# Transformer layer with two-branch attention and a top-4 mixture of experts

A Trainium2 kernel in raw Bass, and a series of changes to it. Each change is traced through the code, then its result is given.

Five engine programs run side by side and are ordered only by semaphores: the sync queue streams weights, the PE multiplies and transposes, the scalar and vector engines move results out of PSUM. After attention and routing, a loop of `n_passes` times `E` = 32 trips handles one expert per trip, with up to `CAP` = 64 tokens each. The vector engine builds the masks `pick` and `spread`, the PE gathers tokens, runs the gate, up and down products, and ACT copies the expert's result from `bank(DOWN)` into `y_half`. `add_to_tokens` adds that result to the sums in banks 4 to 7 one trip later, with `spreadT` as the scatter matrix, and once more after the loops. By the Trainium skill's page "TensorE: Matmul & The Clock Gate", matmuls complete in program order and VectorE's queue is strict FIFO, so one count on a late instruction can stand for earlier ones on that engine.

## The inputs

The reference program's inputs, by name, type and shape:

~~~text
x: float32 [1, 256, 1024]
norm_mix: float32 [1, 1024]
w_in: float32 [1, 1024, 5888]
b_in: float32 [1, 5888]
sinks: float32 [1, 16]
rel_bias: float32 [32, 28]
w_branch_a: float32 [1, 1024, 1024]
w_branch_b: float32 [1, 256, 1024]
w_out: float32 [1, 1024, 1024]
norm_ffn: float32 [1, 1024]
router_w: float32 [1, 1024, 32]
router_b: float32 [1, 32]
w_gate: float32 [1, 32, 1024, 1024]
b_gate: float32 [1, 32, 1024]
w_up: float32 [1, 32, 1024, 1024]
b_up: float32 [1, 32, 1024]
w_down: float32 [1, 32, 1024, 1024]
b_down: float32 [1, 32, 1024]
norm_final: float32 [1024]
~~~

## The kernel

This version passes the check below. Parts that the changes do not touch are left out, as marked.

~~~python
from contextlib import ExitStack
import numpy as np
import concourse.bass as bass
from concourse import mybir
F32 = mybir.dt.float32
I32 = mybir.dt.int32
ALU = mybir.AluOpType
ACT = mybir.ActivationFunctionType
AX = mybir.AxisListType
P = 128
BANK = 512
S, D = 256, 1024
TT = S // P
KC = D // P
DH = 64
QA, KVA = 16, 4
HB, NG = 4, 3
DILATION = (1, 4, 16)
B_HALF = 64
A_HALF = 128
NU = QA + HB * NG
BUCKETS, MAX_DISTANCE = 32, 1024
E, TOPK = 32, 4
CAP = 64
PASSES = S // CAP
FAR = 1000.0
LIMIT, ALPHA, EPS, NEG = 7.0, 1.702, 1e-5, -1e30
SCALE = DH ** -0.5
T_QA, T_KA, T_VA, T_QB, T_KB, T_VB, T_GA, T_GB, T_END = np.cumsum(
    [0, QA * DH, KVA * DH, KVA * DH, HB * NG * DH, HB * NG * DH, HB * NG * DH, D, D]) // P
W_BLOCK = 512
IN_WIDTH = int(T_END) * P
N_BLOCKS = -(-IN_WIDTH // W_BLOCK)
SLOT = 2 * D
SLOTS = 12
RING = SLOTS * SLOT // (KC * W_BLOCK)
QUADS = KC // 2
def t5_buckets(rel):
    half = BUCKETS // 2
    exact = half // 2
    n = np.abs(rel)
    large = exact + (np.log(np.maximum(n, 1) / exact) / np.log(MAX_DISTANCE / exact) * (half - exact)).astype(np.int32)
    return (np.where(rel > 0, half, 0) + np.where(n < exact, n, np.minimum(large, half - 1))).astype(np.int32)
# ... lines 44 to 71 left out
def build(nc, io, out, scratch):
# ... lines 73 to 75 left out
    def jobs_through(b):
        return sum(j[0] <= b for j in jobs)
# ... lines 78 to 81 left out
    GA_N = QA // 2
    ctx = ExitStack()
    front = ExitStack()
    def sb(name, shape, dt=F32, where=ctx):
        return where.enter_context(nc.sbuf_tensor(name, shape, dt))
    def sem(name):
        return ctx.enter_context(nc.semaphore(name))
    with ctx:
        psum = ctx.enter_context(nc.psum_tensor("psum", [P, 8 * BANK], F32))
        def bank(i, n=1):
            return psum[:, i * BANK:(i + n) * BANK]
        ring = sb("ring", [P, SLOTS * SLOT])
        square = sb("square_sb", [P, 4, P])
# ... lines 95 to 99 left out
        def fb(name, shape):
            return sb(name, shape, F32, front)
# ... lines 102 to 112 left out
        BIAS_RING = 4
# ... lines 114 to 138 left out
        router_row = sb("router_row", [1, E])
        down_bias = sb("down_bias", [E, D])
        logits = sb("logits", [P, TT, E])
        top8 = sb("top8", [P, TT, 8])
# ... lines 143 to 146 left out
        few = sb("few", [P, 16])
        weightT = sb("weightT", [E, S])
        rank = sb("rank", [P, TT, PASSES * E + 1])
        passes = sb("passes", [1, 1], I32)
# ... lines 151 to 159 left out
        hidden = sb("hidden", [P, KC, CAP])
        y_half = sb("y_half", [P, BANK])
        squares = h2T[:, :, :].rearrange("p (t c) s -> p t (c s)", t=TT)
        x_in, square_in, rows_in, table_in, gu_bias_in, sinks_in = (sem(n) for n in (
# ... lines 164 to 181 left out
        moe_in, h2_done, h2T_up, h2T_done, logits_up, shift_done, exp_done = (sem(n) for n in (
            "moe_in", "h2_done", "h2T_up", "h2T_done", "logits_up", "shift_done", "exp_done"))
        chosen_done, rank_up, passes_done, weight_done, weightT_up, weightT_done, zeroed = (sem(n) for n in (
            "chosen_done", "rank_up", "passes_done", "weight_done", "weightT_up", "weightT_done", "zeroed"))
        gate_in = [sem(f"gate_in{i}") for i in range(QUADS)]
        up_in = [sem(f"up_in{i}") for i in range(QUADS)]
        down_in = [sem(f"down_in{i}") for i in range(QUADS)]
        gu_used, down_used = sem("gu_used"), sem("down_used")
        pick_done, spread_done, gather_up, xT_done, spreadT_up, spreadT_done = (sem(n) for n in (
            "pick_done", "spread_done", "gather_up", "xT_done", "spreadT_up", "spreadT_done"))
        gu_left, gu_right, guT_up, guT_done, gate_done, sig_done, up_done, gated_done, hidden_done, y_copied = (
            sem(n) for n in ("gu_left", "gu_right", "guT_up", "guT_done", "gate_done", "sig_done", "up_done",
                             "gated_done", "hidden_done", "y_copied"))
        y_up, result_done, y_out = sem("y_up"), sem("result_done"), sem("y_out")
        block = ctx.enter_context(nc.Block())
        def ring_block(b):
            at = (b % RING) * 2 * SLOT
            return ring[:, at:at + KC * W_BLOCK].rearrange("p (c n) -> p c n", c=KC)
        def ring_slot(s, n=1):
            return ring[:, s * SLOT:(s + n) * SLOT].rearrange("p (c n) -> p c n", n=D)
        WA, WB, WOUT = 0, 4, 8
# ... lines 203 to 206 left out
        PROJ, SCORE, TURN, PV = (0, 1), (2, 3), (4, 5), (6, 7)
        GU, GATHER, DOWN, Y = 0, 2, 3, 4
        def window(u):
            w = windows[:, u % BIAS_RING, :]
            return bass.AP(w.tensor, w.offset, [list(w.ap[0]), [P, 2], [1, S]])
        @block.sync
        def _(sp):
            sp.dma_start(x_sb[:, :, :], io["x"][0].rearrange("(t p) d -> p t d", p=P)).then_inc(x_in, 16)
            w_in = io["w_in"][0].rearrange("(c p) n -> p c n", p=P)
            for b in range(N_BLOCKS):
                if b >= RING:
                    sp.wait_ge(job_up, jobs_through(b - RING))
                lo, hi = b * W_BLOCK, min((b + 1) * W_BLOCK, IN_WIDTH)
                sp.dma_start(ring_block(b)[:, :, 0:hi - lo], w_in[:, :, lo:hi]).then_inc(block_in[b % RING], 16)
            sp.wait_ge(job_up, jobs_through(N_BLOCKS - RING + 1))
            sp.dma_start(wa, io["w_branch_a"][0].rearrange("(c p) n -> p c n", p=P)).then_inc(wa_in, 16)
            sp.wait_ge(job_up, jobs_through(N_BLOCKS - RING + 2))
            sp.dma_start(wb, io["w_branch_b"][0].rearrange("(c p) n -> p c n", p=P)).then_inc(wb_in, 16)
            sp.wait_ge(job_up, len(jobs))
            sp.dma_start(wout, io["w_out"][0].rearrange("(c p) n -> p c n", p=P)).then_inc(wout_in, 16)
            wg = io["w_gate"][0].rearrange("e (q c p) n -> e q p c n", c=2, p=P)
            wu = io["w_up"][0].rearrange("e (q c p) n -> e q p c n", c=2, p=P)
            wd = io["w_down"][0].rearrange("e (q c p) n -> e q p c n", c=2, p=P)
            def load_expert(e, it):
                for q in range(QUADS):
                    sp.wait_ge(gu_used, it * QUADS + q + 1)
                    sp.dma_start(gate_w[q], wg[bass.ds(e, 1), q].rearrange("o p c n -> (o p) c n")).then_inc(gate_in[q], 16)
                    sp.dma_start(up_w[q], wu[bass.ds(e, 1), q].rearrange("o p c n -> (o p) c n")).then_inc(up_in[q], 16)
                for q in range(QUADS):
                    sp.wait_ge(down_used, it * QUADS + q + 1)
                    sp.dma_start(down_w[q], wd[bass.ds(e, 1), q].rearrange("o p c n -> (o p) c n")).then_inc(down_in[q], 16)
            with sp.Fori(0, E) as e:
                load_expert(e, e)
            sp.wait_ge(passes_done, 1)
            n = sp.value_load(passes[0:1, 0:1], min_val=1, max_val=PASSES)
            with sp.If(n > 1):
                with sp.Fori(1, n) as p:
                    with sp.Fori(0, E) as e:
                        load_expert(e, p * E + e)
            for tt in range(TT):
                sp.wait_ge(result_done, tt + 1)
                sp.dma_start(out[0, tt * P:(tt + 1) * P, :], h2[:, tt, :]).then_inc(y_out, 16)
            sp.wait_ge(y_out, 16 * TT)
        @block.gpsimd
        def _(pool):
            pool.wait_ge(table_out, 16)
            for u, head in enumerate(unit_heads):
                if u >= BIAS_RING:
                    pool.wait_ge(logits_done, u - BIAS_RING + 1)
                src = bass.AP(scratch.tensor, head * 2 * S, [[1, P], [1, 3 * P]])
                pool.dma_start(windows[:, u % BIAS_RING, :], src).then_inc(window_in[u % BIAS_RING], 16)
        @block.scalar
        def _(act):
            def root(k):
                r = stats[:, 8 * k:8 * k + TT]
                act.wait_ge(inverse_done, k + 1)
                nc.scalar.activation(r, r, ACT.Sqrt).then_inc(root_done, 1)
# ... lines 264 to 301 left out
            def copy_turned(n):
                if n >= 2:
                    act.wait_ge(pv_up, n - 1)
                for i, u in enumerate(range(first_unit[n], first_unit[n + 1])):
                    act.wait_ge(turned_up, u + 1)
                    nc.scalar.copy(probsT[:, n % 2, i].rearrange("p a b c -> p (a b c)"),
                                   bank(TURN[u % 2])).then_inc(turned_copied, 1)
# ... lines 309 to 340 left out
            act.dma_start(router_row[:, :], io["router_b"]).then_inc(moe_in, 16)
            act.dma_start(down_bias[:, :], io["b_down"][0]).then_inc(moe_in, 16)
            for tt in range(TT):
                act.wait_ge(x2_done, tt + 1)
# ... lines 345 to 354 left out
            def copy_gathered(it):
                act.wait_ge(gather_up, it + 1)
                nc.scalar.copy(xT[:, :, :].rearrange("p c s -> p (c s)"), bank(GATHER)).then_inc(xT_done, 1)
            act.wait_ge(passes_done, 1)
            n_passes = act.value_load(passes[0:1, 0:1], min_val=1, max_val=PASSES)
            copy_gathered(0)
            with act.Fori(0, n_passes) as p:
                with act.Fori(0, E) as e:
                    it = p * E + e
                    act.wait_ge(gu_used, it * QUADS + 2 * QUADS)
                    nc.scalar.copy(gu[:, 0:BANK], bank(GU)).then_inc(gu_left, 1)
                    copy_gathered(it + 1)
                    act.wait_ge(gate_done, it + 1)
                    nc.scalar.activation(sig[:, :, :], gate_c[:, :, :], ACT.Sigmoid, scale=ALPHA).then_inc(sig_done, 1)
                    act.wait_ge(down_used, it * QUADS + 2 * QUADS)
                    nc.scalar.copy(y_half[:, :], bank(DOWN)).then_inc(y_copied, 1)
            for tt in range(TT):
                act.wait_ge(x2_done, TT + tt + 1)
# ... lines 373 to 376 left out
        def _(pe):
            mm, tr = nc.tensor.matmul, nc.tensor.transpose
            pe.wait_ge(square_in, 16)
            pe.wait_ge(rows_in, 32)
            nr = int(T_END) + KC
            tr(bank(0)[:, 0:nr], rows[:, :], ident[0:nr, 0:nr]).then_inc(columns_up, 1)
            pe.wait_ge(table_in, 48)
            mm(bank(1)[0:NU, :], rel_sb[:, :], onehot[:, :], start=True, stop=True).then_inc(table_up, 1)
            pe.wait_ge(gu_bias_in, 32)
            for c in range(KC):
# ... lines 387 to 397 left out
            def project(j):
# ... lines 399 to 411 left out
                for c in range(KC):
                    if kind == "turned":
                        last = mm(o[:, 0:S], w[:, c, lo:lo + P], hT[:, c, :], start=c == 0, stop=c == KC - 1)
                    else:
                        mm(o[:, 0:n], hT[:, c, t * P:(t + 1) * P], w[:, c, lo:lo + n], start=c == 0, stop=False)
                if kind == "values":
                    r0 = c0 - T_VA * P if c0 < T_QB * P else KVA * DH + c0 - T_VB * P
                    last = mm(o[:, 0:n], ones[0:1, :], value_bias[0:1, r0:r0 + n], start=False, stop=True)
                last.then_inc(job_up, 1)
            pe.wait_ge(hT_done, KC)
# ... lines 422 to 424 left out
            def scores(n):
                kind, heads = groups[n]
                for i, head in enumerate(heads):
# ... lines 428 to 437 left out
                    for iq in range(2):
                        last = mm(bank(SCORE[u % 2])[:, iq * S:(iq + 1) * S], q[:, iq * P:(iq + 1) * P], k,
                                  start=True, stop=True)
                    last.then_inc(scores_up, 1)
            def turn(n):
                pe.wait_ge(exps_done, 4 * (n + 1))
                for i in range(len(groups[n][1])):
                    u = first_unit[n] + i
                    if u >= 2:
                        pe.wait_ge(turned_copied, u - 1)
                    for jt in range(TT):
                        for iq in range(2):
                            at = (jt * 2 + iq) * P
                            last = tr(bank(TURN[u % 2])[:, at:at + P], probs[:, n % 2, i, iq, jt * P:(jt + 1) * P], ident)
                    last.then_inc(turned_up, 1)
            def weigh(n):
# ... lines 454 to 457 left out
                for iq in range(2):
                    if kind == "A":
                        for i, head in enumerate(heads):
                            o = bank(PV[n % 2])[:, (iq * 2 + i) * DH:(iq * 2 + i + 1) * DH]
                            kv = head // (QA // KVA)
                            for jt in range(TT):
                                last = mm(o, probsT[:, n % 2, i, jt, iq, :], va[:, jt, kv * DH:(kv + 1) * DH],
                                          start=jt == 0, stop=jt == TT - 1)
                    else:
                        o = bank(PV[n % 2])[:, iq * 2 * DH:iq * 2 * DH + DH]
                        for g in range(NG):
                            col = (g * HB + n - GA_N) * DH
                            for jt in range(TT):
                                last = mm(o, probsT[:, n % 2, g, jt, iq, :], vb[:, jt, col:col + DH],
                                          start=g == 0 and jt == 0, stop=g == NG - 1 and jt == TT - 1)
                last.then_inc(pv_up, 1)
# ... lines 474 to 490 left out
            for k in range(5):
                for c in ((2 * k, 2 * k + 1)):
                    for tt in range(TT):
                        last = tr(bank(2 + k)[:, (c % 2) * S + tt * P:(c % 2) * S + (tt + 1) * P],
                                  mix[:, tt, c * P:(c + 1) * P], ident)
                last.then_inc(mixT_up, 1)
            pe.wait_ge(wa_in, 16)
            pe.wait_ge(wb_in, 16)
            pe.wait_ge(mixT_done, 5)
            for f in range(KC):
                pe.wait_ge(gate_copied, len(gate_jobs))
                if f >= 2:
                    pe.wait_ge(products_done, f - 1)
                o = bank(PROJ[f % 2])
                for c in range(KC):
                    mm(o[:, 0:S], wa[:, c, f * P:(f + 1) * P], mixT[:, c, :], start=c == 0, stop=c == KC - 1)
                for c in range(2):
                    last = mm(o[:, S:2 * S], wb[:, c, f * P:(f + 1) * P], mixTb[:, c, :], start=c == 0, stop=c == 1)
                last.then_inc(branch_up, 1)
            pe.wait_ge(wout_in, 16)
            for c in range(KC):
                pe.wait_ge(merged_done, c + 1)
                for tt in range(TT):
                    for nb in range(2):
                        last = mm(bank(2 + 2 * tt + nb), mergedT[:, c, tt * P:(tt + 1) * P],
                                  wout[:, c, nb * BANK:(nb + 1) * BANK], start=c == 0, stop=c == KC - 1)
                if c == 0:
                    last.then_inc(gu_used, QUADS)
            last.then_inc(out_up, 1)
            pe.wait_ge(h2_done, TT)
            for k in range(4):
                for c in (2 * k, 2 * k + 1):
                    for tt in range(TT):
                        last = tr(bank(k)[:, (c % 2) * S + tt * P:(c % 2) * S + (tt + 1) * P],
                                  h2[:, tt, c * P:(c + 1) * P], ident)
                        if c == 0 and tt == 0:
                            last.then_inc(down_used, QUADS)
                last.then_inc(h2T_up, 1)
            pe.wait_ge(moe_in, 80)
            pe.wait_ge(h2T_done, 4)
            for tt in range(TT):
                o = bank(4)[:, tt * E:(tt + 1) * E]
                for c in range(KC):
                    mm(o, h2T[:, c, tt * P:(tt + 1) * P], router[:, c, :], start=c == 0, stop=False)
                last = mm(o, ones[0:1, :], router_row[0:1, :], start=False, stop=True)
            last.then_inc(logits_up, 1)
            pe.wait_ge(chosen_done, 1)
            mm(bank(5)[:, 0:E], tri, chosen[:, 0, :], start=True, stop=True)
            mm(bank(5)[:, E:2 * E], ones, chosen[:, 0, :], start=True, stop=False)
            mm(bank(5)[:, E:2 * E], tri, chosen[:, 1, :], start=False, stop=True)
            mm(bank(5)[:, 2 * E:3 * E], ones, chosen[:, 0, :], start=True, stop=False)
            mm(bank(5)[:, 2 * E:3 * E], ones, chosen[:, 1, :], start=False, stop=True).then_inc(rank_up, 1)
            pe.wait_ge(weight_done, 1)
            for tt in range(TT):
                last = tr(bank(6)[0:E, tt * P:(tt + 1) * P], weight[:, tt, :], ident)
            last.then_inc(weightT_up, 1)
            pe.wait_ge(weightT_done, 1)
            for tt in range(TT):
                for nb in range(2):
                    mm(bank(Y + 2 * tt + nb), weightT[:, tt * P:(tt + 1) * P], down_bias[:, nb * BANK:(nb + 1) * BANK],
                       start=True, stop=False, skip_group_check=True)
            def gather(it):
                pe.wait_ge(pick_done, it + 1)
                for c in range(KC):
                    for tt in range(TT):
                        last = mm(bank(GATHER)[:, c * CAP:(c + 1) * CAP], h2[:, tt, c * P:(c + 1) * P], pick[:, tt, :],
                                  start=tt == 0, stop=tt == TT - 1)
                last.then_inc(gather_up, 1)
            def add_to_tokens(inc=None):
                for tt in range(TT):
                    for half in range(2):
                        r = slice(half * CAP, (half + 1) * CAP)
                        last = mm(bank(Y + 2 * tt + half), spreadT[r, tt * P:(tt + 1) * P], y_half[r, :],
                                  start=False, stop=False, skip_group_check=True)
                return last
            pe.wait_ge(passes_done, 1)
            n_passes = pe.value_load(passes[0:1, 0:1], min_val=1, max_val=PASSES)
            pe.wait_ge(zeroed, 2)
            gather(0)
            with pe.Fori(0, n_passes) as p:
                with pe.Fori(0, E) as e:
                    it = p * E + e
                    pe.wait_ge(xT_done, it + 1)
                    for q in range(QUADS):
                        pe.wait_ge(gate_in[q], 16 * it + 16)
                        pe.wait_ge(up_in[q], 16 * it + 16)
                        for c in range(2):
                            k = 2 * q + c
                            for nb in range(2):
                                cols = slice(nb * BANK, (nb + 1) * BANK)
                                mm(bank(GU + nb)[0:CAP, :], xT[:, k, :], gate_w[q][:, c, cols],
                                   start=k == 0, stop=k == KC - 1)
                                last = mm(bank(GU + nb)[CAP:P, :], xT[:, k, :], up_w[q][:, c, cols],
                                          start=k == 0, stop=k == KC - 1)
                        last.then_inc(gu_used, 1)
                    pe.wait_ge(y_copied, it)
                    add_to_tokens()
                    pe.wait_ge(spread_done, it + 1)
                    for tt in range(TT):
                        last = tr(bank(DOWN)[:, tt * P:(tt + 1) * P], spread[:, tt, :], ident)
                    last.then_inc(spreadT_up, 1)
                    gather(it + 1)
                    pe.wait_ge(gu_left, it + 1)
                    pe.wait_ge(gu_right, it + 1)
                    for c in range(KC):
                        last = tr(bank(GU + c // 4)[:, (c % 4) * P:(c % 4 + 1) * P], gu[:, c * P:(c + 1) * P], ident)
                    last.then_inc(guT_up, 1)
                    pe.wait_ge(spreadT_done, it + 1)
                    pe.wait_ge(hidden_done, it + 1)
                    for q in range(QUADS):
                        pe.wait_ge(down_in[q], 16 * it + 16)
                        for c in range(2):
                            k = 2 * q + c
                            for half in range(2):
                                last = mm(bank(DOWN)[half * CAP:(half + 1) * CAP, :], hidden[:, k, :],
                                          down_w[q][:, c, half * BANK:(half + 1) * BANK], start=k == 0, stop=k == KC - 1)
                        last.then_inc(down_used, 1)
            pe.wait_ge(y_copied, n_passes * E)
            add_to_tokens().then_inc(y_up, 1)
        @block.vector
        def _(dve):
            v = nc.vector
            done, roots = [0], [0]
            def step(ins):
                done[0] += 1
                ins.then_inc(vec, 1)
                dve.wait_ge(vec, done[0])
            def inverse_rms(at, n_sumsq):
                dve.wait_ge(sumsq_done, n_sumsq)
                r = stats[:, at:at + TT]
                step(v.tensor_scalar(r, r, 1.0 / D, EPS, ALU.mult, ALU.add))
                v.reciprocal(r, r).then_inc(inverse_done, 1)
                roots[0] += 1
                dve.wait_ge(root_done, roots[0])
            dve.wait_ge(columns_up, 1)
            v.tensor_copy(columns[:, :], bank(0)[:, 0:int(T_END) + KC]).then_inc(columns_done, 1)
            dve.wait_ge(table_up, 1)
            v.tensor_tensor(table[:, :], table[:, :], bank(1)[0:NU, :], ALU.add).then_inc(table_done, 1)
            dve.wait_ge(gu_bias_up, 1)
            v.tensor_copy(gu_bias[:, :, :, :].rearrange("p e c j -> p (c j) e"),
                          bank(7).rearrange("p (k e) -> p k e", e=E)).then_inc(gu_bias_done, 1)
            inverse_rms(0, TT)
            for tt in range(TT):
                v.tensor_scalar(h[:, tt, :], x_sb[:, tt, :], stats[:, tt:tt + 1], None, ALU.mult).then_inc(h_done, 1)
            for c in range(KC):
                if c % 2 == 0:
                    dve.wait_ge(hT_up, c // 2 + 1)
                g = int(T_END) + c
                v.tensor_scalar(hT[:, c, :], bank(2 + c // 2)[:, (c % 2) * S:(c % 2 + 1) * S], columns[:, g:g + 1], None,
                                ALU.mult).then_inc(hT_done, 1)
            dve.wait_ge(qkv_copied, int(T_VA))
            v.tensor_copy(kaT[DH:P, 0::2, :], kaT[0:DH, 0::2, :])
            v.tensor_copy(kaT[0:DH, 1::2, :], kaT[DH:P, 1::2, :]).then_inc(keys_done, 1)
            def copy_gate(j):
                _, _, _, _, t = gate_jobs[j]
                dve.wait_ge(job_up, len(qkv_jobs) + j + 1)
                f = t - int(T_GA)
                v.tensor_scalar(gates[:, f // KC, f % KC, :], bank(PROJ[(len(qkv_jobs) + j) % 2])[:, 0:S],
                                columns[:, t:t + 1], None, ALU.add).then_inc(gate_copied, 1)
            def logits_of(n):
                kind, heads = groups[n]
                if n >= 2:
                    dve.wait_ge(turned_up, first_unit[n - 1])
                for i in range(len(heads)):
                    u = first_unit[n] + i
                    dve.wait_ge(scores_up, u + 1)
                    dve.wait_ge(window_in[u % BIAS_RING], 16 * (u // BIAS_RING + 1))
                    last = v.scalar_tensor_tensor(probs[:, n % 2, i, :, :], bank(SCORE[u % 2]).rearrange(
                        "p (a b) -> p a b", a=2), SCALE, window(u), ALU.mult, ALU.add)
                    last.then_inc(logits_done, 1)
                dve.wait_ge(logits_done, first_unit[n + 1])
                if kind == "A":
                    step(v.tensor_reduce(peak[:, n % 3, :], probs[:, n % 2, 0:2, :, :].rearrange(
                        "p i q s -> p (i q) s"), AX.X, ALU.max))
                    sk = sinks[:, heads[0]:heads[0] + 2].unsqueeze(2).to_broadcast([P, 2, 2])
                    pk = peak[:, n % 3, :].rearrange("p (i q) -> p i q", i=2)
                    step(v.tensor_tensor(pk, pk, sk, ALU.max))
                    v.tensor_scalar(minus_peak[:, n % 3, :], peak[:, n % 3, :], -1.0, None, ALU.mult).then_inc(peaks_done, 1)
                    v.tensor_tensor(sink_exp[:, n % 3, :].rearrange("p (i q) -> p i q", i=2), sk, pk,
                                    ALU.subtract).then_inc(sinks_sub, 1)
                else:
                    step(v.tensor_reduce(peak[:, n % 3, 0:2], probs[:, n % 2, :, :, :].rearrange(
                        "p i q s -> p q i s"), AX.XY, ALU.max))
                    v.tensor_scalar(minus_peak[:, n % 3, 0:2], peak[:, n % 3, 0:2], -1.0, None,
                                    ALU.mult).then_inc(peaks_done, 1)
            def divide(n):
                kind, heads = groups[n]
                d = den[:, n % 3, :]
                dve.wait_ge(exps_done, 4 * (n + 1))
                if kind == "A":
                    dve.wait_ge(sinks_done, n + 1)
                    step(v.tensor_tensor(d, d, sink_exp[:, n % 3, :], ALU.add))
                    step(v.reciprocal(d, d))
                else:
                    step(v.reciprocal(d[:, 0:2], d[:, 0:2]))
                dve.wait_ge(pv_up, n + 1)
                for iq in range(2):
                    if kind == "A":
                        last = v.tensor_tensor(
                            mix[:, iq, heads[0] * DH:(heads[0] + 2) * DH].rearrange("p (i d) -> p i d", i=2),
                            bank(PV[n % 2])[:, iq * 2 * DH:(iq + 1) * 2 * DH].rearrange("p (i d) -> p i d", i=2),
                            d.rearrange("p (i q) -> p i q", i=2)[:, :, iq:iq + 1].to_broadcast([P, 2, DH]), ALU.mult)
                    else:
                        col = D + (n - GA_N) * DH
                        last = v.tensor_scalar(mix[:, iq, col:col + DH], bank(PV[n % 2])[:, iq * 2 * DH:iq * 2 * DH + DH],
                                               d[:, iq:iq + 1], None, ALU.mult)
                last.then_inc(mix_done, 1)
            logits_of(0)
            j = 0
            for n in range(len(groups)):
                if n + 1 < len(groups):
                    logits_of(n + 1)
                for _ in range(2):
                    if j < len(gate_jobs):
                        copy_gate(j)
                        j += 1
                if n >= 1:
                    divide(n - 1)
            divide(len(groups) - 1)
            dve.wait_ge(gates_done, 2)
            for f in range(KC):
                dve.wait_ge(branch_up, f + 1)
                v.tensor_tensor(products[:, f % 2], gates[:, :, f, :], bank(PROJ[f % 2]).rearrange(
                    "p (j s) -> p j s", j=2), ALU.mult).then_inc(products_done, 1)
                dve.wait_ge(products_done, f + 1)
                v.tensor_tensor(mergedT[:, f, :], products[:, f % 2, 0, :], products[:, f % 2, 1, :],
                                ALU.add).then_inc(merged_done, 1)
            dve.wait_ge(out_up, 1)
            for tt in range(TT):
                v.tensor_tensor(x_sb[:, tt, :], x_sb[:, tt, :], bank(2 + 2 * tt, 2), ALU.add).then_inc(x2_done, 1)
            v.memset(y_half[:, :], 0.0).then_inc(zeroed, 1)
            v.memset(spreadT[:, :], 0.0).then_inc(zeroed, 1)
            v.memset(rank[:, :, :], FAR)
            dve.wait_ge(moe_in, 80)
            inverse_rms(8, 2 * TT)
            for tt in range(TT):
                v.scalar_tensor_tensor(h2[:, tt, :], x_sb[:, tt, :], stats[:, 8 + tt:9 + tt], gain_ffn[:, :],
                                       ALU.mult, ALU.mult).then_inc(h2_done, 1)
            dve.wait_ge(logits_up, 1)
            step(v.tensor_copy(logits[:, :, :], bank(4)[:, 0:TT * E].rearrange("p (t e) -> p t e", t=TT)))
            for tt in range(TT):
                step(v.max(top8[:, tt, :], logits[:, tt, :]))
            v.tensor_scalar(few[:, 0:TT], top8[:, :, 0], -1.0, None, ALU.mult).then_inc(shift_done, 1)
            fourth = top8[:, :, TOPK - 1:TOPK].to_broadcast([P, TT, E])
            v.tensor_tensor(chosen[:, :, :], logits[:, :, :], fourth, ALU.is_gt)
            step(v.tensor_tensor(at_edge[:, :, :], logits[:, :, :], fourth, ALU.is_equal))
            step(v.tensor_reduce(few[:, 2:2 + TT], chosen[:, :, :], AX.X, ALU.add))
            step(v.tensor_scalar(few[:, 2:2 + TT], few[:, 2:2 + TT], -1.0, float(TOPK), ALU.mult, ALU.add))
            for tt in range(TT):
                step(v.tensor_tensor_scan(running[:, tt, :], ones[:, 0:E], at_edge[:, tt, :], 0.0, ALU.mult, ALU.add))
                step(v.tensor_scalar(running[:, tt, :], running[:, tt, :], few[:, 2 + tt:3 + tt], None, ALU.is_le))
            step(v.tensor_tensor(at_edge[:, :, :], at_edge[:, :, :], running[:, :, :], ALU.mult))
            v.tensor_tensor(chosen[:, :, :], chosen[:, :, :], at_edge[:, :, :], ALU.add).then_inc(chosen_done, 1)
            dve.wait_ge(chosen_done, 1)
            dve.wait_ge(exp_done, TT)
            step(v.tensor_tensor(weight[:, :, :], weight[:, :, :], chosen[:, :, :], ALU.mult))
            step(v.tensor_reduce(few[:, 4:4 + TT], weight[:, :, :], AX.X, ALU.add))
            step(v.reciprocal(few[:, 4:4 + TT], few[:, 4:4 + TT]))
            v.tensor_tensor(weight[:, :, :], weight[:, :, :], few[:, 4:4 + TT].unsqueeze(2).to_broadcast([P, TT, E]),
                            ALU.mult).then_inc(weight_done, 1)
            dve.wait_ge(rank_up, 1)
            step(v.tensor_scalar(running[:, :, :], chosen[:, :, :], -FAR, FAR, ALU.mult, ALU.add))
            step(v.tensor_tensor(running[:, :, :], running[:, :, :],
                                 bank(5)[:, 0:TT * E].rearrange("p (t e) -> p t e", t=TT), ALU.add))
            for p in range(PASSES):
                step(v.tensor_scalar(rank[:, :, p * E:(p + 1) * E], running[:, :, :], float(-CAP * p), None, ALU.add))
            step(v.tensor_reduce(few[0:1, 8:9], bank(5)[0:1, 2 * E:3 * E], AX.X, ALU.max))
            for p in range(1, PASSES):
                step(v.tensor_scalar(few[0:1, 8 + p:9 + p], few[0:1, 8:9], float(CAP * p), None, ALU.is_gt))
            step(v.tensor_reduce(few[0:1, 12:13], few[0:1, 9:8 + PASSES], AX.X, ALU.add))
            v.tensor_scalar(passes[:, :], few[0:1, 12:13], 1.0, None, ALU.add).then_inc(passes_done, 1)
            dve.wait_ge(weightT_up, 1)
            v.tensor_copy(weightT[:, :], bank(6)[0:E, 0:S]).then_inc(weightT_done, 1)
            def build_pick(it):
                dve.wait_ge(gather_up, it)
                for tt in range(TT):
                    last = v.tensor_scalar(pick[:, tt, :], slots[:, 0:CAP], rank[:, tt, bass.ds(it, 1)], None, ALU.is_equal)
                last.then_inc(pick_done, 1)
            dve.wait_ge(passes_done, 1)
            n_passes = dve.value_load(passes[0:1, 0:1], min_val=1, max_val=PASSES)
            build_pick(0)
            with dve.Fori(0, n_passes) as p:
                with dve.Fori(0, E) as e:
                    it = p * E + e
                    dve.wait_ge(spreadT_up, it)
                    for tt in range(TT):
                        last = v.tensor_scalar(spread[:, tt, :], slots, rank[:, tt, bass.ds(it, 1)],
                                               weight[:, tt, bass.ds(e, 1)], ALU.is_equal, ALU.mult)
                    last.then_inc(spread_done, 1)
                    build_pick(it + 1)
                    dve.wait_ge(gu_used, it * QUADS + 2 * QUADS)
                    v.tensor_copy(gu[:, BANK:D], bank(GU + 1)).then_inc(gu_right, 1)
                    dve.wait_ge(spreadT_up, it + 1)
                    v.tensor_copy(spreadT[:, :], bank(DOWN)[:, 0:S]).then_inc(spreadT_done, 1)
                    dve.wait_ge(guT_up, it + 1)
                    v.tensor_tensor(guT[:, :, :, :].rearrange("p c j s -> p (c j) s"),
                                    bank(GU, 2).rearrange("p (k s) -> p k s", s=CAP),
                                    gu_bias[:, bass.ds(e, 1), :, :].rearrange("p o c j -> p (o c j)").unsqueeze(2)
                                    .to_broadcast([P, 2 * KC, CAP]), ALU.add).then_inc(guT_done, 1)
                    dve.wait_ge(guT_done, it + 1)
                    v.tensor_scalar(gate_c[:, :, :], guT[:, :, 0, :], LIMIT, None, ALU.min).then_inc(gate_done, 1)
                    v.tensor_scalar(up_c[:, :, :], guT[:, :, 1, :], -LIMIT, LIMIT, ALU.max, ALU.min).then_inc(up_done, 1)
                    dve.wait_ge(up_done, it + 1)
                    dve.wait_ge(gate_done, it + 1)
                    v.scalar_tensor_tensor(up_c[:, :, :], up_c[:, :, :], 1.0, gate_c[:, :, :], ALU.add,
                                           ALU.mult).then_inc(gated_done, 1)
                    dve.wait_ge(gated_done, it + 1)
                    dve.wait_ge(sig_done, it + 1)
                    v.tensor_tensor(hidden[:, :, :], up_c[:, :, :], sig[:, :, :], ALU.mult).then_inc(hidden_done, 1)
            dve.wait_ge(y_up, 1)
            for tt in range(TT):
                v.tensor_tensor(x_sb[:, tt, :], x_sb[:, tt, :], bank(Y + 2 * tt, 2), ALU.add).then_inc(x2_done, 1)
            inverse_rms(16, 3 * TT)
            for tt in range(TT):
                v.scalar_tensor_tensor(h2[:, tt, :], x_sb[:, tt, :], stats[:, 16 + tt:17 + tt], gain_final[:, :],
                                       ALU.mult, ALU.mult).then_inc(result_done, 1)
INPUTS = ["x", "norm_mix", "w_in", "b_in", "sinks", "rel_bias", "w_branch_a", "w_branch_b", "w_out", "norm_ffn",
          "router_w", "router_b", "w_gate", "b_gate", "w_up", "b_up", "w_down", "b_down", "norm_final"]
def kernel(**inputs):
    import concourse.bacc as bacc
    from concourse.bass_utils import run_bass_kernel_spmd
    nc = bacc.Bacc("TRN2", target_bir_lowering=False, num_devices=1)
    given = {name: np.ascontiguousarray(inputs[name]) for name in INPUTS}
    given.update(constants())
    arrays, io = {}, {}
    for name, a in given.items():
        arrays[f"in_{name}"] = a
        io[name] = nc.dram_tensor(f"in_{name}", a.shape, mybir.dt.from_np(a.dtype), kind="ExternalInput").ap()
    out = nc.dram_tensor("out", (1, S, D), F32, kind="ExternalOutput").ap()
    scratch = nc.dram_tensor("bias_table", (NU, 2 * S), F32, kind="Internal").ap()
    build(nc, io, out, scratch)
    r = run_bass_kernel_spmd(nc, [arrays], core_ids=[0])
    return r.results[0]["out"]
~~~

## The check

Each version is built for the chip and then run in the instruction-level simulator with its race detector on. The run must end, and the outputs must be finite and agree with the reference within bounds. A version can fail by a data race (a PSUM bank conflict among them), a semaphore race, a deadlock, NaN or inf, wrong values, a read of memory that it has not written, or a refusal by the build. The simulator fills memory that was never written with NaN and refuses most reads of bytes that still belong to an earlier tile.

## Change 1, to the kernel above

~~~diff
--- before.py
+++ after.py
@@ -565,7 +565,7 @@
                 return last
             pe.wait_ge(passes_done, 1)
             n_passes = pe.value_load(passes[0:1, 0:1], min_val=1, max_val=PASSES)
-            pe.wait_ge(zeroed, 2)
+            pe.wait_ge(zeroed, 1)
             gather(0)
             with pe.Fori(0, n_passes) as p:
                 with pe.Fori(0, E) as e:
~~~

The change lowers the PE's wait on `zeroed` before `gather(0)` from 2 to 1, while the two memsets of `y_half` and `spreadT` still increment it once each. Two things are to be checked: whether the memset of `spreadT` is ordered before the first `add_to_tokens` reads it, and whether `zeroed` at 1 ensures that `y_half` is zero before that same read.

The memset of `spreadT` stands directly behind the memset of `y_half` on the vector queue. Far behind both comes the `v.tensor_scalar(passes[:, :], ...)` that increments `passes_done`, with the router and the ranking in between, most of it in `step`, which waits for each instruction. The PE executes `pe.wait_ge(passes_done, 1)` just above the changed wait. The queue is strict FIFO, so the count on this late instruction stands for both memsets. The PE has passed that wait, so `spreadT` is zero before the first read.

`y_half` is cleared by the first of the two memsets, so it gives the first count on `zeroed`, and `passes_done` covers it as well. At `it` = 0 the line `pe.wait_ge(y_copied, it)` asks for 0 and adds nothing. The other writer, ACT's copy, waits for `down_used` at 8. That count needs iteration 0's down matmuls, which follow `add_to_tokens` on the PE. Both operands are zero at the first read.

Verdict: it passes the check.

Result: the version passed the check.

## Change 2, on top of change 1

~~~diff
--- before.py
+++ after.py
@@ -547,8 +547,9 @@
             pe.wait_ge(weightT_done, 1)
             for tt in range(TT):
                 for nb in range(2):
-                    mm(bank(Y + 2 * tt + nb), weightT[:, tt * P:(tt + 1) * P], down_bias[:, nb * BANK:(nb + 1) * BANK],
-                       start=True, stop=False, skip_group_check=True)
+                    last = mm(bank(Y + 2 * tt + nb), weightT[:, tt * P:(tt + 1) * P],
+                              down_bias[:, nb * BANK:(nb + 1) * BANK], start=True, stop=False, skip_group_check=True)
+            last.then_inc(spreadT_up, 1)
             def gather(it):
                 pe.wait_ge(pick_done, it + 1)
                 for c in range(KC):
@@ -583,7 +584,7 @@
                                 last = mm(bank(GU + nb)[CAP:P, :], xT[:, k, :], up_w[q][:, c, cols],
                                           start=k == 0, stop=k == KC - 1)
                         last.then_inc(gu_used, 1)
-                    pe.wait_ge(y_copied, it)
+                    pe.wait_ge(y_copied, it + 1)
                     add_to_tokens()
                     pe.wait_ge(spread_done, it + 1)
                     for tt in range(TT):
@@ -605,7 +606,7 @@
                                 last = mm(bank(DOWN)[half * CAP:(half + 1) * CAP, :], hidden[:, k, :],
                                           down_w[q][:, c, half * BANK:(half + 1) * BANK], start=k == 0, stop=k == KC - 1)
                         last.then_inc(down_used, 1)
-            pe.wait_ge(y_copied, n_passes * E)
+            pe.wait_ge(y_copied, n_passes * E + 1)
             add_to_tokens().then_inc(y_up, 1)
         @block.vector
         def _(dve):
@@ -718,7 +719,7 @@
             dve.wait_ge(out_up, 1)
             for tt in range(TT):
                 v.tensor_tensor(x_sb[:, tt, :], x_sb[:, tt, :], bank(2 + 2 * tt, 2), ALU.add).then_inc(x2_done, 1)
-            v.memset(y_half[:, :], 0.0).then_inc(zeroed, 1)
+            v.memset(y_half[:, :], 0.0).then_inc(y_copied, 1)
             v.memset(spreadT[:, :], 0.0).then_inc(zeroed, 1)
             v.memset(rank[:, :, :], FAR)
             dve.wait_ge(moe_in, 80)
@@ -762,7 +763,6 @@
             dve.wait_ge(weightT_up, 1)
             v.tensor_copy(weightT[:, :], bank(6)[0:E, 0:S]).then_inc(weightT_done, 1)
             def build_pick(it):
-                dve.wait_ge(gather_up, it)
                 for tt in range(TT):
                     last = v.tensor_scalar(pick[:, tt, :], slots[:, 0:CAP], rank[:, tt, bass.ds(it, 1)], None, ALU.is_equal)
                 last.then_inc(pick_done, 1)
@@ -772,15 +772,16 @@
             with dve.Fori(0, n_passes) as p:
                 with dve.Fori(0, E) as e:
                     it = p * E + e
-                    dve.wait_ge(spreadT_up, it)
+                    dve.wait_ge(spreadT_up, it + 1)
                     for tt in range(TT):
                         last = v.tensor_scalar(spread[:, tt, :], slots, rank[:, tt, bass.ds(it, 1)],
                                                weight[:, tt, bass.ds(e, 1)], ALU.is_equal, ALU.mult)
                     last.then_inc(spread_done, 1)
+                    dve.wait_ge(gather_up, it + 1)
                     build_pick(it + 1)
                     dve.wait_ge(gu_used, it * QUADS + 2 * QUADS)
                     v.tensor_copy(gu[:, BANK:D], bank(GU + 1)).then_inc(gu_right, 1)
-                    dve.wait_ge(spreadT_up, it + 1)
+                    dve.wait_ge(spreadT_up, it + 2)
                     v.tensor_copy(spreadT[:, :], bank(DOWN)[:, 0:S]).then_inc(spreadT_done, 1)
                     dve.wait_ge(guT_up, it + 1)
                     v.tensor_tensor(guT[:, :, :, :].rearrange("p c j s -> p (c j) s"),
~~~

The change moves the `y_half` memset's increment from `zeroed` to `y_copied`, adds a `spreadT_up` increment after the bias matmuls, raises the waits on both except the PE's on `zeroed`, and moves the `gather_up` wait out of `build_pick`. Two things are to be checked: whether each `y_copied` wait still names the intended write of `y_half`, and whether each `spreadT_up` wait still names the intended transposes.

`y_copied` gets 1 from the vector memset and 1 per trip from ACT's copy into `y_half`, so copy `k` brings it to `k + 2`. The memset comes first: ACT's first copy needs `down_used` at 8, which the PE reaches only behind its own wait for `y_copied` at 1. Trip `it` thus names the memset at 0 and copy `it - 1` afterwards, and `n_passes * E + 1` names the last copy. `zeroed` keeps one increment, from the `spreadT` memset, against a wait for 1.

`spreadT_up` gets 1 from the last bias matmul, and the transposes of trip `it` bring it to `it + 2`. The wait for `it + 1` above the `spread` writes names the previous trip's transposes, or the bias matmuls at 0. The wait for `it + 2` names this trip's. The bias matmuls wait for `weightT_done`, given earlier on the vector queue, and the PE's waits above it were passed before `weightT_up`, so no circle closes.

`gather(it)` brings `gather_up` to `it + 1`, exactly what the moved wait asks before `build_pick(it + 1)`. The wait dropped for `build_pick(0)` asked for 0.

Verdict: it passes the check.

Result: the version passed the check.

## Change 3, on top of change 2

~~~diff
--- before.py
+++ after.py
@@ -772,7 +772,7 @@
             with dve.Fori(0, n_passes) as p:
                 with dve.Fori(0, E) as e:
                     it = p * E + e
-                    dve.wait_ge(spreadT_up, it + 1)
+                    dve.wait_ge(spreadT_up, it)
                     for tt in range(TT):
                         last = v.tensor_scalar(spread[:, tt, :], slots, rank[:, tt, bass.ds(it, 1)],
                                                weight[:, tt, bass.ds(e, 1)], ALU.is_equal, ALU.mult)
~~~

The change lowers the vector engine's `spreadT_up` wait at the top of the expert loop from `it + 1` to `it`. Two things are to be checked: whether the previous iteration's transposes have finished reading `spread` before it is rewritten, and whether the first iteration may write `spread` without waiting for the increment that follows the bias matmuls.

In trip `it - 1` the PE reads `spread` in two transposes into `bank(DOWN)`, the second of which carries the increment. With 1 from the bias matmuls already counted, those transposes bring `spreadT_up` to `it + 1`. The lowered wait asks only for `it`, a count reached one trip sooner. However, the vector engine has already passed `dve.wait_ge(spreadT_up, it + 2)` in trip `it - 1`, which there means `it + 1`, before its copy into `spreadT`. The next trip's writes of `spread` come behind that wait in the same program, so the reads are over.

At `it` = 0 the wait asks for 0 and passes at once. The bias matmuls read `weightT` and `down_bias` and write banks 4 to 7, so they do not touch `spread`. The loop's transposes read it, and they wait for `spread_done` at 1, which the second write gives. The lower wait still asks for 2 in that trip, so the bias increment alone cannot pass for the transposes.

Verdict: it passes the check.

Result: the version passed the check.

## Change 4, on top of change 2

~~~diff
--- before.py
+++ after.py
@@ -606,7 +606,7 @@
                                 last = mm(bank(DOWN)[half * CAP:(half + 1) * CAP, :], hidden[:, k, :],
                                           down_w[q][:, c, half * BANK:(half + 1) * BANK], start=k == 0, stop=k == KC - 1)
                         last.then_inc(down_used, 1)
-            pe.wait_ge(y_copied, n_passes * E + 1)
+            pe.wait_ge(y_copied, n_passes * E)
             add_to_tokens().then_inc(y_up, 1)
         @block.vector
         def _(dve):
~~~

The change lowers the PE's `y_copied` wait after the expert loops from `n_passes * E + 1` to `n_passes * E`. Two things are to be checked: whether `spreadT` holds the last iteration's values when the final `add_to_tokens` reads it, and whether the scalar engine's last copy into `y_half` is complete before that same read.

Let N be `n_passes * E`. In the last trip, `it` = N - 1, the vector engine copies `bank(DOWN)[:, 0:S]` into `spreadT` and brings `spreadT_done` to N. The PE passes `pe.wait_ge(spreadT_done, it + 1)`, which is N there, before the down matmuls. `spreadT` therefore holds the last trip's values when the code behind the loops runs.

`y_copied` has 1 from the memset, so ACT's copy of trip `k` brings it to `k + 2` and the last copy to N + 1. The count N comes from the copy of trip N - 2, and the PE already waited for it inside the last trip. The lowered wait passes at once, and the PE goes from its last down matmul into the four matmuls that read `y_half`.

That down matmul brings `down_used` to 4N + 4, which releases ACT's last `nc.scalar.copy(y_half[:, :], bank(DOWN))`. Nothing orders this write against those reads. ACT overwrites `y_half` while the final `add_to_tokens` is still reading it, which is a data race.

Verdict: it fails with a data race.

Result: the version failed with a data race.

~~~text
RaceCondition: Single-core race (core 0)
WRITE(y_half) without proper synchronization with prior op READ(y_half) which is PE instruction #3364, but this WRITE is only synchronized with PE instructions through #3361.
Prior Instruction I-1777 :  PE Matmult out=[dt.float32@psum_set+3072:[[4096, 128], [1, 512]]] in=[dt.float32@y_half_set:[[512, 64], [1, 512]], dt.float32@spreadT_set+128:[[256, 64], [1, 128]]] start_tensor_calc=False stop_tensor_calc=False tile_size=(64, 128) tile_position=(0, 0) 
Current Instruction I-560 : ACT TensorCopy wait:S[down_used]>=R[Activation_tmp_547] out=[dt.float32@y_half_set:[[512, 128], [1, 512]]] in=[dt.float32@psum_set+1536:[[4096, 128], [1, 512]]]  update:S[y_copied]++1
~~~

## Change 5, on top of change 2

~~~diff
--- before.py
+++ after.py
@@ -777,7 +777,6 @@
                         last = v.tensor_scalar(spread[:, tt, :], slots, rank[:, tt, bass.ds(it, 1)],
                                                weight[:, tt, bass.ds(e, 1)], ALU.is_equal, ALU.mult)
                     last.then_inc(spread_done, 1)
-                    dve.wait_ge(gather_up, it + 1)
                     build_pick(it + 1)
                     dve.wait_ge(gu_used, it * QUADS + 2 * QUADS)
                     v.tensor_copy(gu[:, BANK:D], bank(GU + 1)).then_inc(gu_right, 1)
~~~

The change removes the vector engine's wait for `gather_up` to reach `it + 1` before `build_pick(it + 1)` in the expert loop. Two things are to be checked: whether `gather(0)` has finished reading `pick` before `build_pick(1)` overwrites it, and whether in every later iteration `gather(it)` has finished reading `pick` before `build_pick(it + 1)` overwrites it.

`build_pick(0)` runs before the loop and brings `pick_done` to 1, and `gather(0)` then reads `pick` in `KC` times `TT` = 16 matmuls. In trip 0 the vector engine waits for `spreadT_up` at 1, writes `spread` twice and goes straight into `build_pick(1)`. That count of 1 comes from the last bias matmul, which stands ahead of `gather(0)` on the PE, so it says nothing about the 16 reads. No other wait on the PE lies between the two builds. `pick` is one buffer, indexed only by `tt`, so the vector engine overwrites it while `gather(0)` is still reading: a data race in the first trip.

For `it` of 1 and above, the PE issues `gather(it)` in trip `it - 1`, ahead of the transposes that bring `guT_up` to `it`. The vector engine passes `dve.wait_ge(guT_up, it + 1)`, which is `it` in that trip, before it enters trip `it`. Matmuls complete in program order, so those gathers are over. The later trips hold, and the first does not.

Verdict: it fails with a data race.

Result: the version failed with a data race.

~~~text
RaceCondition: Single-core race (core 0)
WRITE(pick) without proper synchronization with prior op READ(pick) which is PE instruction #860, but this WRITE is only synchronized with PE instructions through #849.
Prior Instruction I-1642 :  PE Matmult out=[dt.float32@psum_set+1344:[[4096, 128], [1, 64]]] in=[dt.float32@pick_set:[[128, 128], [1, 64]], dt.float32@h2_set+640:[[2048, 128], [1, 128]]] start_tensor_calc=True stop_tensor_calc=False tile_size=(128, 128) tile_position=(0, 0) 
[cut]
~~~

## Change 6, on top of change 2

~~~diff
--- before.py
+++ after.py
@@ -584,7 +584,7 @@
                                 last = mm(bank(GU + nb)[CAP:P, :], xT[:, k, :], up_w[q][:, c, cols],
                                           start=k == 0, stop=k == KC - 1)
                         last.then_inc(gu_used, 1)
-                    pe.wait_ge(y_copied, it + 1)
+                    pe.wait_ge(y_copied, it)
                     add_to_tokens()
                     pe.wait_ge(spread_done, it + 1)
                     for tt in range(TT):
~~~

The change lowers the PE's `y_copied` wait before `add_to_tokens` inside the expert loop from `it + 1` to `it`. Two things are to be checked: whether `y_half` holds the previous iteration's completed copy when `add_to_tokens` reads it, and whether the scalar engine has finished reading `bank(DOWN)` before the transposes of `spread` overwrite it.

`y_copied` stands at 1 after the memset, and ACT's copy of trip `k` brings it to `k + 2`. Trip `it` reads the copy of trip `it - 1`, which gives the count `it + 1`. The lowered wait asks for `it`. In trip 1 that is 1, which the memset alone has given.

The PE's other waits do not cover this copy. `xT_done` and, through `sig_done` and `hidden_done`, the sigmoid lie ahead of it in ACT's program. The PE can therefore start `add_to_tokens` and read `y_half` while ACT's copy of trip 0 has not finished writing it. This is a data race on `y_half`.

ACT's copy also reads all of `bank(DOWN)`, and the transposes of `spread` overwrite its first 256 columns. They wait for `spread_done`, which the vector engine gives without any wait on that copy, so this place is open too. The Trainium skill's page "PSUM — Partial Sum Buffer" names such a write against a read in one bank a collision. The `y_half` read is met first because `add_to_tokens` precedes the transposes on the PE.

Verdict: it fails with a data race.

Result: the version failed with a data race.

~~~text
RaceCondition: Single-core race (core 0)
READ(y_half) without proper synchronization with prior op WRITE(y_half) which is Activation instruction #147, but this READ is only synchronized with Activation instructions through #146.
Prior Instruction I-560 : ACT TensorCopy wait:S[down_used]>=R[Activation_tmp_547] out=[dt.float32@y_half_set:[[512, 128], [1, 512]]] in=[dt.float32@psum_set+1536:[[4096, 128], [1, 512]]]  update:S[y_copied]++1
Current Instruction I-1710 :  PE Matmult wait:S[y_copied]>=R[PE_tmp_1660] out=[dt.float32@psum_set+2048:[[4096, 128], [1, 512]]] in=[dt.float32@y_half_set:[[512, 64], [1, 512]], dt.float32@spreadT_set:[[256, 64], [1, 128]]] start_tensor_calc=False stop_tensor_calc=False tile_size=(64, 128) tile_position=(0, 0) 
~~~

## Change 7, to the kernel above

~~~diff
--- before.py
+++ after.py
@@ -762,7 +762,6 @@
             dve.wait_ge(weightT_up, 1)
             v.tensor_copy(weightT[:, :], bank(6)[0:E, 0:S]).then_inc(weightT_done, 1)
             def build_pick(it):
-                dve.wait_ge(gather_up, it)
                 for tt in range(TT):
                     last = v.tensor_scalar(pick[:, tt, :], slots[:, 0:CAP], rank[:, tt, bass.ds(it, 1)], None, ALU.is_equal)
                 last.then_inc(pick_done, 1)
~~~

The change removes the wait for `gather_up` to reach `it` from `build_pick`, so the vector engine writes `pick` without that wait at each call. Two things are to be checked: whether in later iterations `gather(it)` has finished reading `pick` before `build_pick(it + 1)` overwrites it, and whether `gather(0)` has finished reading `pick` before `build_pick(1)` overwrites it.

For `it` of 1 and above, `gather(it)` is issued by the PE in trip `it - 1`, ahead of the transposes whose last one brings `guT_up` to `it`. In that same trip the vector engine executes `dve.wait_ge(guT_up, it + 1)`, which there is `it`, and only later reaches `build_pick(it + 1)` in trip `it`. Matmuls complete in program order, so `gather(it)` has finished with `pick`. The later trips hold without the removed line.

`gather(0)` stands before the PE's loop. It starts once `build_pick(0)` has brought `pick_done` to 1, and its 16 matmuls read `pick`. The vector engine's last effective wait on the PE is `dve.wait_ge(weightT_up, 1)`, given ahead of the bias matmuls and `gather(0)`. In trip 0, `dve.wait_ge(spreadT_up, it)` asks for 0 and passes at once. Two writes of `spread` follow, and then `build_pick(1)`.

`pick` has no second copy, since it is indexed only by `tt`. The vector engine overwrites it while `gather(0)` is still reading, which is a data race.

Verdict: it fails with a data race.

Result: the version failed with a data race.

~~~text
RaceCondition: Single-core race (core 0)
WRITE(pick) without proper synchronization with prior op READ(pick) which is PE instruction #854, but this WRITE is only synchronized with PE instructions through #845.
Prior Instruction I-1636 :  PE Matmult out=[dt.float32@psum_set+1152:[[4096, 128], [1, 64]]] in=[dt.float32@pick_set:[[128, 128], [1, 64]], dt.float32@h2_set+256:[[2048, 128], [1, 128]]] start_tensor_calc=True stop_tensor_calc=False tile_size=(128, 128) tile_position=(0, 0) 
[cut]
~~~
